# A change to a kernel

A Trainium2 kernel in Tile. Each change is traced through the code before it is run; then its result is given, and at the end why.

## The inputs

From the reference program:

~~~python
D_MODEL = 1024
BATCH = 1
SEQ = 256
DEPTH = 2
N_A = DEPTH // 2
N_B = DEPTH - N_A
POOL_WINDOWS = (2, 4, 8, 16)
POOL_GROUPS = len(POOL_WINDOWS)
GC = D_MODEL // POOL_GROUPS
N_HEADS = 16
HEAD_DIM = D_MODEL // N_HEADS
D_FF = 4 * D_MODEL
Q_BLOCK = 128
EPS = 1e-6
DEPTH_2 = 1
D_MIX = D_MODEL
D_CONV = D_MIX // 2
D_ATTN = D_MIX - D_CONV
CONV_WIDTH = 3
CONV_GROUPS = 8
HEAD_DIM_2 = 64
V_DIM = 2 * HEAD_DIM_2
N_HEADS_2 = D_ATTN // V_DIM
Q_WIDTH = N_HEADS_2 * 2 * HEAD_DIM_2
D_IN = 3 * D_CONV + 2 * Q_WIDTH + N_HEADS_2 * V_DIM
N_EXPERT_GROUPS = 4
EXPERTS_PER_GROUP = 8
TOP_K = 2
D_EXPERT = D_MODEL // 2
_drawn_inputs = setup_inputs
def setup_inputs(seed=0):
    out = dict(first_inputs(seed))
    for name, value in second_inputs(seed + 1).items():
        if name != "x":
            out[name + "_2"] = value
    return out
def setup_inputs(seed=0):
    import zlib
    import numpy as np
    out = dict(_drawn_inputs(seed))
    spreads = {}
    factors = {'attn_norm_g_2': 3.504,
     'conv_out_g_2': 12.953,
     'q_norm_g_2': 7.354,
     'k_norm_g_2': 8.0,
     'lambda_q1_2': 6.329,
     'lambda_k1_2': 5.414,
     'lambda_q2_2': 4.479,
     'lambda_k2_2': 8.0,
     'attn_subln_g_2': 8.0,
     'ffn_norm_g_2': 4.293}
    for name, (base, spread) in spreads.items():
        noise = np.random.default_rng([zlib.crc32(name.encode()), seed]).standard_normal(out[name].shape)
        drawn = base * np.exp(spread * noise) if base else spread * noise
        out[name] = __import__('jax').numpy.asarray(drawn.astype(out[name].dtype))
    for name, factor in factors.items():
        out[name] = (out[name] * factor).astype(out[name].dtype)
    return out
~~~

## The kernel

This version passes the check below. Parts that the changes do not touch are left out, as marked.

~~~python
import math
from contextlib import ExitStack
import concourse.bass as bass
import concourse.tile as tile
from concourse import mybir
from concourse.bass import ds as ds_
from concourse._compat import with_exitstack
F32 = mybir.dt.float32
F32R = mybir.dt.float32r
BF = mybir.dt.bfloat16
I32 = mybir.dt.int32
AF = mybir.ActivationFunctionType
OP = mybir.AluOpType
AX = mybir.AxisListType
PSUM = bass.MemoryType.PSUM
T, D = 256, 1024
KT = D // 128
EPS = 1e-6
LAM_INIT = 0.8 - 0.6 * math.exp(0.0)
WINDOWS = (2, 4, 8, 16)
NRING = 5
RINGS = 3, 5, 5
CAP = 64
OVER = CAP
def dram(ap, offset, dims):
    return bass.AP(tensor=ap.tensor, offset=ap.offset + offset, ap=dims)
class Weights:
    def __init__(self, nc, ring, parts, ahead):
        self.nc, self.ring, self.parts, self.ahead = nc, ring, parts, ahead
        self.src, self.tiles, self.used, self.share = [], [], 0, False
        self.slots = [(self.piece(ring), -1)] * NRING
        self.halves, self.taken = [], 0
    def add(self, ap, a, b):
        self.src.append([(ap, a, b, 0, 2048)])
    def add_two(self, w, blocks):
        self.src.append([(w[r:r + 256, c:c + 512].rearrange("(k p) f -> p k f", p=128), 2, 512, i * 1024, 1024)
                         for i, (r, c) in enumerate(blocks)])
    def add_cols(self, w, c0):
        for h in range(2):
            self.add(w[h * 512:(h + 1) * 512, c0:c0 + 512].rearrange("(k p) f -> p k f", p=128), 4, 512)
    def add_rows(self, w, r0):
        for h in range(2):
            self.add(w[r0 + h * 256:r0 + (h + 1) * 256, :].rearrange("(k p) f -> p k f", p=128), 2, 1024)
    @staticmethod
    def piece(pool):
        return lambda: pool.tile([128, 2048], F32, name="w", tag="w")
    def grow(self, new, n):
        self.slots = [(new, -1)] * n + self.slots
        self.pump()
    def pump(self):
        while len(self.tiles) < len(self.src):
            i = min(range(len(self.slots)), key=lambda j: self.slots[j][1])
            new, last = self.slots[i]
            if last >= self.used:
                return
            t = new()
            for ap, a, b, o, n in self.src[len(self.tiles)]:
                self.nc.sync.dma_start(t[:, o:o + n].rearrange("p (a b) -> p a b", a=a), ap)
            self.slots[i] = new, len(self.tiles)
            self.tiles.append(t)
    def whole(self, i):
        return self.tiles[self.dense + i]
    def done(self, n):
        self.used += n
        self.pump()
    def split(self, pool=False):
        i = len(self.halves)
        pool = pool or self.share and i % 2
        raw = self.tiles[i // 2][:, (i % 2) * 1024:(i % 2 + 1) * 1024]
        h = self.parts.tile([128, 1024], F32R, name="wh", tag="wh")
        lo = self.parts.tile([128, 1024], F32R, name="wl", tag="wl")
        self.nc.scalar.activation(h, raw, AF.Copy)
        (self.nc.gpsimd if pool else self.nc.vector).tensor_tensor(lo, raw, h.bitcast(F32), OP.subtract)
        self.halves.append((h, lo))
        if i % 2:
            self.used += 1
            self.pump()
    def look(self, n, pool=False):
        while len(self.halves) < min(self.taken + n, 2 * self.dense):
            self.split(pool)
    def take(self):
        self.look(1)
        r = self.halves[self.taken]
        self.halves[self.taken] = None
        self.taken += 1
        self.look(self.ahead)
        return r
@with_exitstack
def tile_block(ctx, tc, x, pool_w, pool_scale, w_q, w_kv, kv_norm_g, w_o, w_up, w_down, mix_pre_g, mix_post_g,
               mlp_pre_g, mlp_post_g, attn_norm_g, w_in, conv_w, conv_out_g, q_norm_g, k_norm_g,
               lambda_q1, lambda_k1, lambda_q2, lambda_k2, attn_subln_g, w_out, ffn_norm_g,
               w_router_group, w_router_expert, w_exp_gate, w_exp_up, w_exp_down, out, stop=None, dbg=None):
    nc = tc.nc
    PE, ACT, DVE, POOL = nc.tensor, nc.scalar, nc.vector, nc.gpsimd
    ring = ctx.enter_context(tc.tile_pool(name="ring", bufs=NRING))
    con = ctx.enter_context(tc.tile_pool(name="con", bufs=1))
    st = ctx.enter_context(tc.tile_pool(name="st", bufs=1))
    ps = ctx.enter_context(tc.tile_pool(name="ps", bufs=1, space=PSUM))
    ctx.enter_context(tc.manual_schedule())
    def two_banks(name):
        return ps.tile([128, 2, 512], F32, name=name, tag="B", bufs=2)
    def bank(tag, name):
        if tag == "B":
            return two_banks(name)[:, 0]
        return ps.tile([128, 512], F32, name=name, tag=tag, bufs=4)
    def pair(tag, name):
        if tag == "B":
            t = two_banks(name)
            return [t[:, 0], t[:, 1]]
        return [bank(tag, name), bank(tag, name)]
    def mm(o, l, r, start=False, stop=False):
        PE.matmul(o, l, r, start=start, stop=stop, skip_group_check=True)
    xtok = st.tile([128, 2, D], F32, name="xtok", tag="xtok")
    for t in range(2):
        nc.sync.dma_start(xtok[:, t], x[0, t * 128:(t + 1) * 128, :])
    ds = ctx.enter_context(ExitStack())
    parts = ds.enter_context(tc.tile_pool(name="parts", bufs=6))
    W = Weights(nc, ring, parts, 4)
    W.add(pool_w[0].rearrange("g (k p) d -> p (g k) d", p=128), 8, 256)
    rows = con.tile([128, 128], F32, name="rows")
    base, n = {}, 0
    def grow(name, ap):
        nonlocal n
        k = ap.shape[0]
        base[name] = n
        nc.sync.dma_start(rows[n:n + k, :], ap)
        n += k
    grow("mix_pre", mix_pre_g.rearrange("l (k p) -> (l k) p", p=128))
    grow("scale", pool_scale[0].rearrange("(k p) -> k p", p=128))
    W.pump()
    for name, ap in (("mix_post", mix_post_g), ("mlp_pre", mlp_pre_g), ("mlp_post", mlp_post_g)):
# ... lines 132 to 134 left out
    grow("conv_g", conv_out_g[0].rearrange("(k p) -> k p", p=128))
    grow("conv_w", conv_w[0].rearrange("l (k p) -> (l k) p", p=128))
    for name, ap in (("qn", q_norm_g), ("kn", k_norm_g)):
        base[name] = n
# ... lines 139 to 142 left out
    NG = n
    def add_mlp(l):
        for g in range(9):
            if g < 8:
                W.add_cols(w_up[l], g * 512)
            if g:
                W.add_rows(w_down[l], (g - 1) * 512)
# ... lines 150 to 164 left out
    W.add_rows(w_out[0], 0)
    W.dense = len(W.src)
    we = [w[0].rearrange("g e a b -> (g e) a b") for w in (w_exp_gate, w_exp_up, w_exp_down)]
    for e in range(0, 32, 2):
# ... lines 169 to 174 left out
    act = ds.enter_context(tc.tile_pool(name="act", bufs=1))
    tmp_stack = ds.enter_context(ExitStack())
    tmp = tmp_stack.enter_context(tc.tile_pool(name="tmp", bufs=2))
    mean_d = con.tile([128, 128], F32, name="mean_d")
    DVE.memset(mean_d, 1.0 / D)
    def warm(o, src, n=3):
        for _ in range(n):
            mm(o, mean_d, src, start=True, stop=True)
    warm_in = tmp.tile([128, 512], F32, name="wi", tag="t2", bufs=6)
    DVE.memset(warm_in, 1.0)
    warm(bank("B", "warm"), warm_in, 3)
    ones = con.tile([128, 128], F32, name="ones")
    DVE.memset(ones, 1.0)
    ident = con.tile([128, 128], F32, name="ident")
    POOL.affine_select(ident, ones, pattern=[[1, 128]], compare_op=OP.is_equal, fill=0.0, base=0,
                       channel_multiplier=-1)
    first = ds.enter_context(ExitStack())
    fp = first.enter_context(tc.tile_pool(name="first", bufs=1))
    band = fp.tile([128, 4, 272], F32, name="band")
# ... lines 194 to 198 left out
    for b, m in zip(bands, (144, 128)):
        POOL.affine_select(b, b, pattern=[[0, 4], [1, m]], compare_op=OP.is_ge, fill=0.0, base=0,
                           channel_multiplier=-1)
        for g, w in enumerate(WINDOWS):
            POOL.affine_select(b[:, g], b[:, g], pattern=[[-1, m]], compare_op=OP.is_gt, fill=0.0, base=w,
                               channel_multiplier=1)
    eps = con.tile([128, 1], F32, name="eps")
    DVE.memset(eps, EPS)
    negones = con.tile([128, 128], F32, name="negones")
    DVE.memset(negones, -1.0)
    negtri = con.tile([128, 128], F32, name="negtri")
    POOL.affine_select(negtri, negones, pattern=[[-1, 128]], compare_op=OP.is_ge, fill=0.0, base=0,
                       channel_multiplier=1)
    ACT.preload_act_table_set("natural_log_exp_and_others")
    order4, order32 = con.tile([128, 4], F32, name="order4"), con.tile([128, 32], F32, name="order32")
    slots = con.tile([128, CAP], F32, name="slots")
    halves = con.tile([128, 2], F32, name="halves")
    onesb, trib = con.tile([128, 128], BF, name="onesb"), con.tile([128, 128], BF, name="trib")
    def gate_consts():
        POOL.iota(order4, pattern=[[-1, 4]], base=4, channel_multiplier=0, allow_small_or_imprecise_dtypes=True)
        POOL.iota(order32, pattern=[[-1, 32]], base=32, channel_multiplier=0, allow_small_or_imprecise_dtypes=True)
        POOL.iota(slots, pattern=[[1, CAP]], base=1, channel_multiplier=0, allow_small_or_imprecise_dtypes=True)
        DVE.memset(halves, 0.0)
        DVE.memset(halves[0:64, 0:1], 1.0)
        DVE.memset(halves[64:128, 1:2], 1.0)
        DVE.memset(onesb, 1.0)
        POOL.affine_select(trib, onesb, pattern=[[1, 128]], compare_op=OP.is_gt, fill=0.0, base=0,
                           channel_multiplier=-1)
    def wide(a, n):
        return a.unsqueeze(len(a.shape)).to_broadcast(list(a.shape) + [n])
    def gcol(name, i):
        return col[:, base[name] + i:base[name] + i + 1]
    def rsq(a, add, o, w):
        y = tmp.tile([128, 512], F32, name="ry", tag="t2", bufs=6)[:, :w]
        u = tmp.tile([128, 512], F32, name="ru", tag="t2", bufs=6)[:, :w]
        ACT.activation(y, a, AF.Ln, bias=eps if add else 0.0)
        ACT.activation(y, y, AF.Exp, scale=-0.5)
        DVE.tensor_tensor(u, y, y, OP.mult)
        DVE.scalar_tensor_tensor(u, a, add, u, op0=OP.add, op1=OP.mult)
        DVE.scalar_tensor_tensor(o, u, -3.0, y, op0=OP.add, op1=OP.mult)
    def split_act(src, scale, h, lo):
        if scale is None:
            ACT.activation(h, src, AF.Copy)
            DVE.tensor_tensor(lo, src, h.bitcast(F32), OP.subtract)
        else:
            ACT.activation(h, src, AF.Identity, scale=scale)
            DVE.scalar_tensor_tensor(lo, src, scale, h.bitcast(F32), op0=OP.mult, op1=OP.subtract)
    def three(o, wh, wl, ah, al, start, stop):
        mm(o, wh, ah, start=start)
        mm(o, wh, al)
        mm(o, wl, ah, stop=stop)
    xT = st.tile([128, KT, T], F32, name="xT")
    def new_parts():
        h = st.tile([128, KT, T], F32R, name="xh", tag="xh")
        lo = st.tile([128, KT, T], F32R, name="xl", tag="xl")
        return [h[:, k] for k in range(KT)], [lo[:, k] for k in range(KT)]
    class Post:
        def __init__(self, scale=None, c=None):
            self.banks, self.scale, self.c = [], scale, c
            self.s = tmp.tile([128, 512], F32, name="sqs", tag="sqs", bufs=1)
            self.p = None
        def square(self, bank_):
            b = len(self.banks)
            self.banks.append(bank_)
            q = self.s if b == 0 else tmp.tile([128, 512], F32, name="sq", tag="t2", bufs=6)
            for j in range(2 if self.scale or b == 3 else 1):
                w = slice(j * 256, (j + 1) * 256) if self.scale or b == 3 else slice(0, 512)
                if self.scale is None:
                    ACT.activation(q[:, w], bank_[:, w], AF.Square)
                else:
                    ACT.activation(q[:, w], bank_[:, w], AF.Square, scale=self.scale(2 * b + j))
            if b in (1, 2):
                DVE.tensor_tensor(self.s, self.s, q, OP.add)
            self.q = q
        def finish(self, gain):
            self.p = bank("B", "stat")[:, :T]
            if self.c is not None:
                mm(self.p, ident, self.c, start=True)
            for i, a in enumerate((self.s[:, :T], self.s[:, T:], self.q[:, :T], self.q[:, T:])):
                mm(self.p, mean_d, a, start=self.c is None and i == 0, stop=i == 3)
            warm(bank("B", "warm"), self.q)
            self.r, self.gain = tmp.tile([128, T], F32, name="rb", tag="rb", bufs=2), gain
            rsq(self.p, 0.0 if self.c is not None else EPS, self.r, T)
        def new_x(self, nxt):
            h, lo, g = nxt
            s = tmp.tile([128, 512], F32, name="xs", tag="xs", bufs=1)
            for k in range(KT + 1):
                if k < KT:
                    t = tmp.tile([128, T], F32, name="xt", tag="xt", bufs=2)
                    DVE.scalar_tensor_tensor(t, self.banks[k // 2][:, (k % 2) * 256:(k % 2 + 1) * 256], self.gain(k),
                                             self.r, op0=OP.mult, op1=OP.mult)
                    DVE.tensor_tensor(xT[:, k], xT[:, k], t, OP.add)
                    ACT.activation(h[k], xT[:, k], AF.Identity, scale=g(k))
                if k:
                    DVE.scalar_tensor_tensor(lo[k - 1], xT[:, k - 1], g(k - 1), h[k - 1].bitcast(F32), op0=OP.mult,
# ... lines 294 to 298 left out
        def x_square(self, s, b):
            q = s if b == 0 else tmp.tile([128, 512], F32, name="xq", tag="t2", bufs=6)
            ACT.activation(q.rearrange("p (a t) -> p a t", a=2), xT[:, 2 * b:2 * b + 2], AF.Square)
            if b:
                POOL.tensor_tensor(s, s, q, OP.add)
    def x_stat_end(s, tag="B"):
        p = bank(tag, "xstat")[:, :T]
        mm(p, mean_d, s[:, :T], start=True)
        mm(p, mean_d, s[:, T:], stop=True)
        return p
    def proj(xh, xl, tag="B", stagger=None):
        b = pair(tag, "pj")
        def piece(s, h, lo, js):
            for kk in range(2):
                k = 2 * s + kk
                for w, a in ((h, xh), (lo, xh), (h, xl)):
                    for j in js:
                        c = kk * 512 + j * 128
                        mm(b[j // 2][:, (j % 2) * 256:(j % 2 + 1) * 256], w[:, c:c + 128], a[k],
                           start=k == 0 and j % 2 == 0 and w is h and a is xh, stop=k == 7 and a is xl)
        for s in range(2 if stagger else 4):
            piece(s, *W.take(), range(4))
            yield None
        if stagger:
            two = [W.take(), W.take()]
            for i in range(2):
                for s in (2, 3):
                    if s == 3:
                        stagger(None, i)
                    piece(s, *two[s - 2], (2 * i, 2 * i + 1))
                stagger(b[i], i)
        yield b
    def run(gen):
        r = None
        for r in gen:
            pass
        return r
    def mlp(xh, xl, xs, l, nxt):
        acc = [bank("A", "acc") for _ in range(4)]
        uh, ul = [None] * 8, [None] * 8
        c = tmp.tile([128, T], F32, name="cadd", tag="cadd", bufs=1)
        def up(g):
            b = run(proj(xh, xl))
            uh[g] = act.tile([128, 4, T], F32R, name="uh", tag="uh", bufs=2)
            ul[g] = act.tile([128, 4, T], F32R, name="ul", tag="ul", bufs=2)
            for i in range(2):
                r = tmp.tile([128, 512], F32, name="relu", tag="t2", bufs=6)
                u = tmp.tile([128, 512], F32, name="usq", tag="t2", bufs=6)
                ACT.activation(r, b[i], AF.Relu)
                DVE.tensor_tensor(u, r, r, OP.mult)
                v = u.rearrange("p (a t) -> p a t", a=2)
                split_act(v, None, uh[g][:, 2 * i:2 * i + 2], ul[g][:, 2 * i:2 * i + 2])
        def down_piece(g, s, h, lo, js):
            for j in js:
                o = acc[j // 2][:, (j % 2) * 256:(j % 2 + 1) * 256]
                three(o, h[:, j * 128:(j + 1) * 128], lo[:, j * 128:(j + 1) * 128], uh[g][:, s], ul[g][:, s],
                      g == 0 and s == 0 and j % 2 == 0, g == 7 and s == 3)
        up(0)
        for g in range(8):
            if g < 7:
                up(g + 1)
            if g == 1:
                p = x_stat_end(xs)
                t = tmp.tile([128, T], F32, name="xt", tag="xt", bufs=2)
                DVE.tensor_scalar(t, p, EPS, None, op0=OP.add)
                DVE.scalar_tensor_tensor(c, t, EPS, t, op0=OP.mult, op1=OP.mult)
            last = g == 7
            for s in range(2 if last else 4):
                h, lo = W.take()
                down_piece(g, s, h, lo, range(8))
        two = [W.take(), W.take()]
        P = Post(c=c)
        for b in range(4):
            for js in ((2 * b, 2 * b + 1),) if b < 3 else ((6,), (7,)):
                for s in (2, 3):
                    down_piece(7, s, *two[s - 2], js)
            P.square(acc[b])
        P.finish(lambda k: post[:, 16 + 8 * l + k:17 + 8 * l + k])
        return P.new_x(nxt)
    ms = con.tile([128, 2], F32, name="ms")
    r0 = con.tile([128, 2], F32, name="r0")
    for t in range(2):
        sq0 = act.tile([128, D], F32, name="sq0", tag="uh", bufs=2)
        ACT.activation(sq0, xtok[:, t], AF.Square, scale=1.0 / 32, accum_out=ms[:, t:t + 1])
    for t, b in enumerate(bands):
        DVE.scalar_tensor_tensor(b[:, :, 0:128], ident[:, None, :].to_broadcast([128, 4, 128]), 0.5, b[:, :, 0:128],
# ... lines 385 to 395 left out
    col = con.tile([128, NG], F32, name="col")
    col0 = con.tile([128, 24], F32, name="col0")
# ... lines 398 to 402 left out
    def pooled(g):
        b = bank("A", "pool")
        for j in range(2):
            f = slice((2 * g + j) * 128, (2 * g + j + 1) * 128)
            o = b[:, j * 256:(j + 1) * 256]
            mm(o[:, 0:144], xtok[:, 0, f], band[:, g, 0:144], start=j == 0)
            mm(o[:, 128:256], xtok[:, 1, f], band[:, g, 144:272], stop=True)
        return b
    bs = [pooled(g) for g in range(4)]
    for k in range(0, KT, 2):
        src = [bs[k // 2][:, j * 256:(j + 1) * 256] for j in range(2)]
# ... lines 414 to 421 left out
    P = Post(lambda k: col0[:, 16 + k:17 + k])
    W.ahead = 0
# ... lines 424 to 436 left out
    post = con.tile([128, 40], F32, name="post")
    for i, nm in enumerate(("mix_post", "mlp_post")):
        DVE.tensor_scalar(post[:, i * 16:(i + 1) * 16], col[:, base[nm]:base[nm] + 16], -0.5, None, op0=OP.mult)
    DVE.tensor_tensor(post[:, 0:8], post[:, 0:8], col[:, base["scale"]:base["scale"] + 8], OP.mult)
# ... lines 441 to 444 left out
    W.ahead = 4
    xh, xl = new_parts()
    xs = P.new_x((xh, xl, lambda k: gcol("mlp_pre", k)))
    lamrows = tmp.tile([128, 512], F32, name="lamrows", tag="t2", bufs=6)[:, :256].rearrange("p (a b) -> p a b", a=4)
    for i, ap in enumerate((lambda_q1, lambda_k1, lambda_q2, lambda_k2)):
        nc.sync.dma_start(lamrows[:, i], dram(ap, 0, [[0, 128], [1, 64]]))
    wr = con.tile([128, KT, 36], F32, name="wr")
# ... lines 452 to 457 left out
    lam = con.tile([128, 4], F32, name="lam")
    prod = tmp.tile([128, 512], F32, name="prod", tag="t2", bufs=6)[:, :128].rearrange("p (a b) -> p a b", a=2)
# ... lines 460 to 466 left out
    kvh, kvl = new_parts()
    xs = mlp(xh, xl, xs, 0, (kvh, kvl, lambda k: gcol("kv", k)))
    if stop == "mlp0":
        nc.sync.dma_start(dbg, xT)
        return
    at_stack = ds.enter_context(ExitStack())
    at = at_stack.enter_context(tc.tile_pool(name="at", bufs=1))
    V = st.tile([128, 2, D], F32, name="V", tag="xtok")
    def proj_tok(xh, xl, tag):
        b = pair(tag, "pv")
        for s in range(4):
            h, lo = W.take()
            for kk in range(2):
                k = 2 * s + kk
                c = slice(kk * 512, (kk + 1) * 512)
                for w, a in ((h, xh), (lo, xh), (h, xl)):
                    for t in range(2):
                        mm(b[t], a[k][:, t * 128:(t + 1) * 128], w[:, c], start=k == 0 and w is h and a is xh,
                           stop=k == 7 and a is xl)
            yield None
        yield b
    v0 = run(proj_tok(kvh, kvl, "B"))
    p = x_stat_end(xs)
    r = at.tile([128, T], F32, name="r")
    rsq(p, EPS, r, T)
    qh = [t[:, k] for t in [act.tile([128, 4, T], F32R, name="qh", tag="uh", bufs=2) for _ in range(2)] for k in range(4)]
    ql = [t[:, k] for t in [act.tile([128, 4, T], F32R, name="ql", tag="ul", bufs=2) for _ in range(2)] for k in range(4)]
    for k in range(KT):
        split_act(xT[:, k], gcol("mix_pre", 8 + k), qh[k], ql[k])
    v1 = run(proj_tok(kvh, kvl, "A"))
    rt = bank("B", "rt")
    for t in range(2):
        PE.transpose(rt[:, t * 128:(t + 1) * 128], r[:, t * 128:(t + 1) * 128], ident)
    rcol = at.tile([128, 2], F32, name="rcol")
    DVE.tensor_scalar(rcol, rt[:, 0:256:128], -0.5, None, op0=OP.mult)
    for i, b in enumerate((v0, v1)):
        for t in range(2):
            ACT.activation(V[:, t, i * 512:(i + 1) * 512], b[t], AF.Identity, scale=rcol[:, t:t + 1])
    kT = at.tile([128, KT, T], F32, name="kT")
    qT = [at.tile([128, 4, T], F32, name="qT", bufs=2) for _ in range(2)]
    r2 = r[:, None, :].to_broadcast([128, 2, T])
    def evac_scaled(b, dst, f):
        for i in range(2):
            DVE.scalar_tensor_tensor(dst[:, 2 * i:2 * i + 2], b[i].rearrange("p (a t) -> p a t", a=2), f, r2,
                                     op0=OP.mult, op1=OP.mult)
    evac_scaled(run(proj(kvh, kvl, "A")), kT[:, 0:4], -0.5)
    evac_scaled(run(proj(kvh, kvl, "A")), kT[:, 4:8], -0.5)
    evac_scaled(run(proj(qh, ql, "A")), qT[0], -0.0625)
    oh, ol = new_parts()
    zb, eb, sb = {}, {}, {}
    def s0(i):
# ... lines 518 to 524 left out
        eb[i] = at.tile([128, 2, 384], F32, name="e", tag="e", bufs=3)
        sb[i] = at.tile([128, 2, 384], F32, name="sp", tag="sp", bufs=2)
        ACT.activation(eb[i], z, AF.Abs)
        ACT.activation(eb[i], eb[i], AF.Exp, scale=-1.0)
        ACT.activation(eb[i], eb[i], AF.Ln, bias=1.0)
        DVE.scalar_tensor_tensor(sb[i], z, 0.0, eb[i], op0=OP.max, op1=OP.add)
        diag_zero(sb[i])
    def diag_zero(a):
        for h in range(2):
            d = a[:, h].rearrange("p (b t) -> p b t", b=3)[:, 0:3:2]
            POOL.affine_select(d, d, pattern=[[0, 2], [1, 128]], compare_op=OP.is_gt, fill=0.0, base=0,
                               channel_multiplier=-1)
    def s1(i):
        for h in range(2):
            mm(zb[i][:, h, 0:384], negtri, sb[i][:, h])
            mm(zb[i][:, h, 128:256], negones, sb[i][:, h, 256:384], stop=True)
        ACT.activation(eb[i], zb[i][:, :, 0:384], AF.Exp)
        diag_zero(eb[i])
    def s2(i, o):
        for t in range(2):
            for h in range(2):
                c = (2 * i + h) * 64
                mm(o[h * 64:(h + 1) * 64, t * 128:T], V[:, t, c:c + 64], eb[i][:, h, t * 256:(256, 384)[t]],
                   start=t == 0, stop=t == 1)
        split_act(o, None, oh[i], ol[i])
    wo = [None, None]
    def wo_step(g, s, js=(0, 1)):
        if s == 0:
            wo[g] = pair("A", "wo")
        h, lo = W.take() if js[0] == 0 else wo_step.held
        wo_step.held = h, lo
        for i in js:
            for kk in range(2):
                for j in range(2):
                    c = kk * 512 + (2 * i + j) * 128
                    three(wo[g][i][:, j * 256:(j + 1) * 256], h[:, c:c + 128], lo[:, c:c + 128], oh[2 * s + kk],
                          ol[2 * s + kk], s == 0 and kk == 0 and j == 0, s == 3 and kk == 1)
    q1 = proj(qh, ql, "A")
    s0(0)
    s0(1)
    next(q1)
    for i in range(KT):
# ... lines 567 to 576 left out
        if i >= 1:
            if i == 7:
                ob = two_banks("o67")
            s2(i - 1, bank("A", "o")[:, :T] if i < 7 else ob[:, 0, :T])
        if i + 2 < KT:
            s0(i + 2)
# ... lines 583 to 588 left out
    P = Post()
# ... lines 590 to 594 left out
    P.square(wo[1][1])
    at_stack.close()
    P.finish(lambda k: post[:, 8 + k:9 + k])
    xh, xl = new_parts()
    xs = P.new_x((xh, xl, lambda k: gcol("mlp_pre", 8 + k)))
    if stop == "mix1":
        nc.sync.dma_start(dbg, xT)
        return
    anh, anl = new_parts()
    xs = mlp(xh, xl, xs, 1, (anh, anl, lambda k: gcol("attn", k)))
    if stop == "mlp1":
        nc.sync.dma_start(dbg, xT)
        return
    a2_stack, aq_stack = ds.enter_context(ExitStack()), ds.enter_context(ExitStack())
    a2 = a2_stack.enter_context(tc.tile_pool(name="a2", bufs=1))
    aq = aq_stack.enter_context(tc.tile_pool(name="aq", bufs=1))
    r = a2.tile([128, T], F32, name="r")
    c2 = a2.tile([128, T], F32, name="c2")
    c22 = c2[:, None, :].to_broadcast([128, 2, T])
    rr2 = a2.tile([128, T], F32, name="rr2")
    rsq2 = rr2[:, None, :].to_broadcast([128, 2, T])
    tcol = aq.tile([128, 4], F32, name="tcol")
    rq = aq.tile([128, 2, 8], F32, name="rq")
    blk2 = aq.tile([128, 2], F32, name="blk2")
    V2 = aq.tile([128, 2, 512], F32, name="V2")
    qn = aq.tile([128, 4, T], F32, name="qn")
    kn = aq.tile([128, 4, T], F32, name="kn")
    cs = a2.tile([128, 4, T], F32, name="cs")
    u = a2.tile([128, 4, T + 2], F32, name="u")
    yc = a2.tile([128, 4, T], F32, name="yc")
    ct = a2.tile([128, 4, T], F32, name="ct")
    mixh = [t[:, k] for t in [act.tile([128, 4, T], F32R, name="mh", tag="uh", bufs=2) for _ in range(2)]
            for k in range(4)]
    mixl = [t[:, k] for t in [act.tile([128, 4, T], F32R, name="ml", tag="ul", bufs=2) for _ in range(2)]
            for k in range(4)]
    def norm_square(src, w):
        q = tmp.tile([128, 512], F32, name="gq", tag="t2", bufs=6)[:, :w]
        ACT.activation(q, src, AF.Square)
        return q
    def norm_apply(src, stat, add, gain, dst, w):
        rr = tmp.tile([128, 512], F32, name="rr", tag="t2", bufs=6)[:, :w]
        if add is None:
            rsq(stat, EPS, rr, w)
        else:
            a = tmp.tile([128, 512], F32, name="ga", tag="t2", bufs=6)[:, :w]
            DVE.tensor_tensor(a.rearrange("p (a t) -> p a t", t=T), stat.rearrange("p (a t) -> p a t", t=T), add, OP.add)
            rsq(a, 0.0, rr, w)
        n = w // len(gain)
        for i, g in enumerate(gain):
            DVE.scalar_tensor_tensor(dst[i], src[:, i * n:(i + 1) * n], g, rr[:, i * n:(i + 1) * n], op0=OP.mult,
                                     op1=OP.mult)
    def flat(a):
        return a.rearrange("p a t -> p (a t)")
    def normed(b, dst, g):
        q = [norm_square(b[i], 512) for i in range(2)]
        for i in range(2):
            yield
            st_ = bank("A", "gstat")
            mm(st_, blk, q[i], start=True, stop=True)
            norm_apply(b[i], st_, c22, [g], [flat(dst[:, 2 * i:2 * i + 2])], 512)
        yield
    hs = {}
    def h0(h):
# ... lines 658 to 662 left out
        for c in range(2):
            mm(z[:, c, 0:128], identb, maskb)
            mm(z[:, c, 256:384], identb, maskb, stop=True)
        m = aq.tile([128, 4, 2], F32, name="m", tag="m", bufs=2)
        rh = rq[:, :, 2 * h:2 * h + 2]
        DVE.tensor_reduce(m[:, 0], z[:, :, 0:128], axis=AX.X, op=OP.max, negate=True)
        DVE.tensor_reduce(m[:, 1], z[:, :, 128:384], axis=AX.X, op=OP.max, negate=True)
        DVE.tensor_tensor(m[:, 0:2], m[:, 0:2], rh, OP.mult)
        pr = aq.tile([128, 2, 384], F32, name="pr", tag="pr", bufs=2)
        for c in range(2):
            for t, w in enumerate((slice(0, 128), slice(128, 384))):
                ACT.activation(pr[:, c, w], z[:, c, w], AF.Exp, bias=m[:, t, c:c + 1], scale=rh[:, t, c:c + 1],
                               accum_out=m[:, 2 + t, c:c + 1])
        DVE.reciprocal(m[:, 2:4], m[:, 2:4])
# ... lines 677 to 681 left out
    def h1(h):
        z, pr = hs[h]
        for i in range(3):
            PE.transpose(z[:, 0, i * 128:(i + 1) * 128], pr[:, 0, i * 128:(i + 1) * 128], ident)
        aT = aq.tile([128, 384], F32, name="aT", tag="aT", bufs=2)
        ACT.activation(aT, z[:, 0, :384], AF.Copy)
        hs[h] = z, aT
    def h2(h):
        z, aT = hs[h]
        o = z[:, 1, 0:T]
        c = slice(h * 128, (h + 1) * 128)
        mm(o, V2[:, 0, c], aT[:, 0:256], start=True)
        mm(o[:, 128:256], V2[:, 1, c], aT[:, 256:384], stop=True)
        hs[h] = z, norm_square(o, T)
    def h3(h):
        z, q = hs[h]
        st_ = z[:, 0, 0:T]
        mm(st_, mean_v, q, start=True, stop=True)
        y = tmp.tile([128, T], F32, name="yo", tag="xt", bufs=2)
        norm_apply(z[:, 1, 0:T], st_, None, [g2[:, 2:3]], [y], T)
        split_act(y, None, mixh[4 + h], mixl[4 + h])
    def conv_u(b):
        for i in range(2):
            DVE.tensor_tensor(u[:, 2 * i:2 * i + 2, 2:], b[i].rearrange("p (a t) -> p a t", a=2),
                              cs[:, 2 * i:2 * i + 2], OP.mult)
    def conv_y(j):
        o = (yc, cs, ct)[j]
        for k in range(4):
            ACT.activation(o[:, k], u[:, k, j:j + T], AF.Identity, scale=gcol("conv_w", 4 * j + k))
        if j:
            POOL.tensor_tensor(yc, yc, o, OP.add)
    def conv_gate(b):
        for i in range(2):
            v = flat(yc[:, 2 * i:2 * i + 2])
            DVE.tensor_tensor(v, v, b[i], OP.mult)
        return [norm_square(flat(yc[:, 2 * i:2 * i + 2]), 512) for i in range(2)]
    def conv_out(b, q, i):
        mm(b[i], blk, q[i], start=True, stop=True)
        norm_apply(flat(yc[:, 2 * i:2 * i + 2]), b[i], c22, [g2[:, 3 + 2 * i + j:4 + 2 * i + j] for j in range(2)],
                   [yc[:, 2 * i + j] for j in range(2)], 512)
        for j in range(2):
            split_act(yc[:, 2 * i + j], None, mixh[2 * i + j], mixl[2 * i + j])
    pq, pk = proj(anh, anl, "B"), proj(anh, anl, "B")
    pv = proj_tok(anh, anl, "A")
    pc, px, pb = [proj(anh, anl, "A") for _ in range(3)]
    def steps(g, n=1):
        for _ in range(n):
            q = next(g)
        return q
    W.share = True
    steps(pk, 4)
    p = x_stat_end(xs, "A")
    rsq(p, EPS, r, T)
    DVE.tensor_scalar(c2, p, EPS, EPS, op0=OP.add, op1=OP.mult)
    DVE.scalar_tensor_tensor(rr2, r, 0.25, r, op0=OP.mult, op1=OP.mult)
    blk = a2.tile([128, 128], F32, name="blk")
    DVE.memset(blk, 0.0)
    for h in range(2):
        DVE.memset(blk[h * 64:(h + 1) * 64, h * 64:(h + 1) * 64], 1.0 / 64)
    mean_v = aq.tile([128, 128], F32, name="mean_v")
    DVE.memset(mean_v, 1.0 / 128)
    identb = aq.tile([128, 128], BF, name="identb")
    DVE.tensor_copy(identb, ident)
    maskb = aq.tile([128, 128], BF, name="maskb")
    DVE.memset(maskb, 0.0)
    POOL.affine_select(maskb, maskb, pattern=[[-1, 128]], compare_op=OP.is_ge, fill=-1.0e30, base=0,
                       channel_multiplier=1)
    g2 = a2.tile([128, 8], F32, name="g2")
    DVE.tensor_scalar(g2[:, 0:1], gcol("qn", 0), 0.125, None, op0=OP.mult)
    DVE.tensor_scalar(g2[:, 1:2], gcol("kn", 0), -0.5, None, op0=OP.mult)
    DVE.tensor_scalar(g2[:, 2:3], gcol("subln", 0), -0.5 * (1.0 - LAM_INIT), None, op0=OP.mult)
    DVE.tensor_scalar(g2[:, 3:7], col[:, base["conv_g"]:base["conv_g"] + 4], -0.5, None, op0=OP.mult)
    DVE.memset(blk2, 0.0)
    for h in range(2):
        DVE.memset(blk2[h * 64:(h + 1) * 64, h:h + 1], 1.0 / 64)
    POOL.memset(u[:, :, 0:2], 0.0)
    kb = steps(pk)
    nk = normed(kb, kn, g2[:, 1:2])
    steps(nk)
    steps(pq, 2)
    steps(nk)
    steps(pq)
    steps(nk)
    qb = steps(pq, 2)
    sq = []
    for i in range(2):
        sq.append(norm_square(qb[i], 512))
        ACT.activation(flat(qn[:, 2 * i:2 * i + 2]), qb[i], AF.Identity, scale=g2[:, 0:1])
    gate_consts()
    steps(pv)
    rt = bank("A", "rt")
    for i, a in enumerate((r, c2)):
# ... lines 774 to 777 left out
    rcol = aq.tile([128, 2], F32, name="rcol")
    DVE.tensor_scalar(rcol, tcol[:, 0:2], -0.5, None, op0=OP.mult)
    qs = bank("A", "qs")
    for t in range(2):
        for j in range(4):
            o = t * 8 + 2 * j
            mm(qs[:, o:o + 2], sq[j // 2][:, (j % 2) * 256 + t * 128:(j % 2) * 256 + (t + 1) * 128], blk2, start=True,
               stop=True)
    qa = aq.tile([128, 2, 8], F32, name="qa")
    for t in range(2):
        DVE.tensor_scalar(qa[:, t], qs[:, t * 8:(t + 1) * 8], tcol[:, 2 + t:3 + t], None, op0=OP.add)
    rsq(flat(qa), 0.0, flat(rq), 16)
    DVE.tensor_scalar(rq, rq, -0.5, None, op0=OP.mult)
    steps(pv)
    h0(0)
    steps(pv)
    h0(1)
    vb = steps(pv, 2)
    for t in range(2):
        ACT.activation(V2[:, t], vb[t], AF.Identity, scale=rcol[:, t:t + 1])
    steps(pc)
    h1(0)
    steps(pc)
    h2(0)
    h1(1)
    steps(pc)
    h3(0)
    h2(1)
    cb = steps(pc, 2)
    h3(1)
    for i in range(2):
        DVE.tensor_tensor(cs[:, 2 * i:2 * i + 2], cb[i].rearrange("p (a t) -> p a t", a=2), rsq2, OP.mult)
    steps(px)
    h0(2)
    steps(px)
    h0(3)
    steps(px)
    xb = steps(px, 2)
    h1(2)
    conv_u(xb)
    steps(pb)
    h2(2)
    h1(3)
    conv_y(0)
    steps(pb)
    h3(2)
    h2(3)
    conv_y(1)
    steps(pb)
    h3(3)
    conv_y(2)
    bb = steps(pb, 2)
    cq = conv_gate(bb)
    for name in ("xh", "xl"):
        W.grow(lambda n=name: st.tile([128, KT, T], F32R, name="w", tag=n).bitcast(F32).rearrange("p k t -> p (k t)"), 1)
    ob = [two_banks("wout") for _ in range(2)]
    def out_piece(s, h, lo, ts=(0, 1)):
        k = (4 + s) % 8
        for t in ts:
            f = slice(t * 128, (t + 1) * 128)
            for w, a in ((h, mixh), (lo, mixh), (h, mixl)):
                for i in range(2):
                    mm(ob[t][:, i], a[k][:, f], w[:, i * 512:(i + 1) * 512], start=s == 0 and w is h and a is mixh,
                       stop=s == 7 and a is mixl)
    xk = st.tile([128, 2, D], F32, name="xk", tag="xtok")
    def x_tokens(t, i):
        b = bank("A", "xkb")
        for k in range(4):
            PE.transpose(b[:, k * 128:(k + 1) * 128], xT[:, 4 * i + k, t * 128:(t + 1) * 128], ident)
        ACT.activation(xk[:, t, i * 512:(i + 1) * 512], b, AF.Copy)
    aq_stack.close()
    right = ctx.enter_context(ExitStack())
    def open_ring(i):
        pool = right.enter_context(tc.tile_pool(name=f"ring{i}", bufs=RINGS[i], side="right", reuse_waits="tile"))
        W.grow(W.piece(pool), RINGS[i])
    open_ring(0)
    out_piece(0, *W.take())
    x_tokens(0, 0)
    conv_out(bb, cq, 0)
    out_piece(1, *W.take())
    x_tokens(0, 1)
    conv_out(bb, cq, 1)
    out_piece(2, *W.take())
    x_tokens(1, 0)
    out_piece(3, *W.take())
    x_tokens(1, 1)
    a2_stack.close()
    tmp_stack.close()
    open_ring(1)
    hT = st.tile([128, KT, T], F32, name="hT", tag="xT")
    lg = bank("A", "lg")
    tr = {}
    def h_add(t):
        for i in range(2):
            w = slice(i * 512, (i + 1) * 512)
            DVE.tensor_tensor(xk[:, t, w], xk[:, t, w], ob[t][:, i], OP.add)
    def h_transpose(t, i):
        b = bank("A", "ht")
        for k in range(4):
            PE.transpose(b[:, k * 128:(k + 1) * 128], xk[:, t, i * 512 + k * 128:i * 512 + (k + 1) * 128], ident)
        dst, src = hT[:, 4 * i:4 * i + 4, t * 128:(t + 1) * 128], b.rearrange("p (k f) -> p k f", k=4)
        if i:
            ACT.activation(dst, src, AF.Copy)
        else:
            DVE.tensor_copy(dst, src)
    def logits(t):
        for k in range(KT):
            mm(lg[:, t * 36:(t + 1) * 36], hT[:, k, t * 128:(t + 1) * 128], wr[:, k], start=t == 0 and k == 0, stop=k == 7)
    four = [W.take() for _ in range(4)]
    for s in range(4):
        out_piece(4 + s, *four[s], (0,))
    h_add(0)
    for s in range(4):
        out_piece(4 + s, *four[s], (1,))
        if s in (1, 2):
            h_transpose(0, s - 1)
    h_add(1)
    if stop == "h2":
        nc.sync.dma_start(dbg, xk)
        return
    ds.close()
    mo = ctx.enter_context(tc.tile_pool(name="mo", bufs=1, reuse_waits="tile"))
    open_ring(2)
    def small(name, *shape):
        return mo.tile([128] + list(shape), F32, name=name)
# ... lines 903 to 907 left out
    scr = mo.tile([128, D], F32, name="scr", tag="yl")
    for t in range(2):
        ACT.activation(scr, xk[:, t], AF.Square, accum_out=sm[:, t:t + 1])
    L = small("L", 2, 36)
# ... lines 912 to 916 left out
    def first_max(vals, n, order, o, mx, tmp_):
        DVE.tensor_reduce(mx, vals, axis=AX.X, op=OP.max)
        DVE.tensor_tensor(o, vals, wide(mx, n), OP.is_equal)
        DVE.tensor_tensor(o, o, order[:, None, :].to_broadcast([128, 2, n]), OP.mult)
        DVE.tensor_reduce(tmp_, o, axis=AX.X, op=OP.max)
        DVE.tensor_tensor(o, o, wide(tmp_, n), OP.is_equal)
    t2 = small("t2", 2)
    em = small("em", 2, 32)
    o4 = small("o4", 2, 4)
    s1_, s2_ = small("s1_", 2, 32), small("s2_", 2, 32)
    m1, m2 = small("m1", 2), small("m2", 2)
    first_max(Lg, 4, order4, oh4, m, t2)
    DVE.tensor_scalar(o4, oh4, 2.0e30, -1.0e30, op0=OP.mult, op1=OP.add)
    DVE.tensor_tensor(em.rearrange("p t (g e) -> p t g e", g=4), Le.rearrange("p t (g e) -> p t g e", g=4), wide(o4, 8),
                      OP.min)
    first_max(em, 32, order32, s1_, m1, t2)
    DVE.scalar_tensor_tensor(em, s1_, -3.0e30, em, op0=OP.mult, op1=OP.add)
    first_max(em, 32, order32, s2_, m2, t2)
    sel = mo.tile([128, 2, 32], BF, name="sel")
    DVE.tensor_tensor(sel, s1_, s2_, OP.add)
    rkp = bank("A", "rank")
    for t in range(2):
        o = rkp[:, t * 32:(t + 1) * 32]
        mm(o, trib, sel[:, t], start=t == 0, stop=t == 0)
        if t:
            mm(o, onesb, sel[:, 0], stop=True)
    for t in range(2):
        mm(rkp[:, 64:96], onesb, sel[:, t], stop=t == 1)
    rk = small("rk", 2, 32)
    DVE.scalar_tensor_tensor(rk, rkp[:, 0:64].rearrange("p (t e) -> p t e", t=2), 1.0, sel, op0=OP.add, op1=OP.mult)
    OHT, XG, CSL, YS = {}, {}, {}, {}
    def onehot(q):
        o = mo.tile([128, 2, 4, CAP], F32, name="oh", tag="oh", bufs=2)
        for t in range(2):
            DVE.tensor_tensor(o[:, t], slots[:, None, :].to_broadcast([128, 4, CAP]), wide(rk[:, t, 4 * q:4 * q + 4], CAP),
                              OP.is_equal)
        OHT[q] = o
    def gather(q):
        o = OHT[q].rearrange("p t e c -> p t (e c)")
        XG[q] = st.tile([128, KT, 256], F32, name="xg", tag="xT")
        for k in range(0, KT, 2):
# ... lines 958 to 962 left out
            for j in range(2):
                dst, src, g = XG[q][:, k + j], b[:, j * 256:(j + 1) * 256], gcol("ffn", k + j)
                if j:
                    DVE.tensor_scalar(dst, src, g, None, op0=OP.mult)
                else:
                    ACT.activation(dst, src, AF.Identity, scale=g)
    ms, rr, u = sm[:, 0:2], sm[:, 2:4], sm[:, 4:6]
    DVE.tensor_scalar(ms, ms, 1.0 / D, EPS, op0=OP.mult, op1=OP.add)
    ACT.activation(rr, ms, AF.Ln)
    ACT.activation(rr, rr, AF.Exp, scale=-0.5)
    DVE.tensor_tensor(u, rr, rr, OP.mult)
    DVE.tensor_tensor(u, u, ms, OP.mult)
# ... lines 975 to 981 left out
    DVE.tensor_tensor(m2, m2, rr, OP.mult)
    ACT.activation(e4, d4, AF.Exp)
    ACT.activation(m2, m2, AF.Exp)
    ACT.preload_act_table(AF.Silu)
    DVE.tensor_reduce(gt, e4, axis=AX.X, op=OP.add)
    DVE.reciprocal(gt, gt)
    DVE.tensor_scalar(m1, m2, 1.0, None, op0=OP.add)
# ... lines 989 to 1001 left out
    cmi = mo.tile([128, 1], I32, name="cmi")
    DVE.tensor_reduce(cmax, rkp[:, 64:96], axis=AX.X, op=OP.max)
    DVE.tensor_copy(cmi, cmax)
    def slot_side(p):
# ... lines 1006 to 1011 left out
        ot = mo.tile([128, T], F32R, name="ot", tag="ot", bufs=2)
        ACT.activation(ot, b[:, :T], AF.Copy)
        c = mo.tile([128, 4], F32, name="cs", tag="cs", bufs=2)
# ... lines 1015 to 1017 left out
    def first_products(p, i):
        q, o = p // 2, (p % 2) * 128
        b = bank("A", "gu")
        for h in range(2):
            w = [W.whole(12 * p + 4 * i + 2 * h + j) for j in range(2)]
            for kk in range(4):
                k = 4 * h + kk
                for j in range(2):
                    mm(b[j * 64:(j + 1) * 64], XG[q][:, k, o + j * 64:o + (j + 1) * 64], w[j][:, kk * 512:(kk + 1) * 512],
                       start=k == 0, stop=k == 7)
            W.done(2)
        return b
    def hidden(p, g, u):
        s = mo.tile([128, 512], F32, name="silu", tag="silu")
        ACT.activation(s, g, AF.Silu, scale=CSL[p][2])
        DVE.scalar_tensor_tensor(s, s, CSL[p][1], u, op0=OP.mult, op1=OP.mult)
        return s
    def down_products(p, s):
# ... lines 1036 to 1038 left out
        sT = mo.tile([128, 4, 128], F32, name="sT", tag="sT")
# ... lines 1040 to 1051 left out
        yh = mo.tile([128, D], F32R, name="yh", tag="yh")
        yl = mo.tile([128, D], F32R, name="yl", tag="yl")
# ... lines 1054 to 1058 left out
    NP = 16
    def combine(p):
        for t in range(2):
            for i in range(2):
                for j in range(2):
                    mm(acc[t][:, i], CSL[p][0][:, t * 128:(t + 1) * 128], YS[p][j][:, i * 512:(i + 1) * 512],
                       start=p == 0 and j == 0, stop=p == NP - 1 and j == 1)
# ... lines 1066 to 1078 left out
    res = st.tile([128, 2, D], F32, name="res", tag="xT")
# ... lines 1080 to 1084 left out
    with tc.If(over > OVER):
        with tc.tile_pool(name="ov", bufs=1) as ov:
            rest = ov.tile([128, 2, 32], F32, name="rest")
            DVE.tensor_scalar(rest, rk, float(CAP), None, op0=OP.is_gt)
            DVE.tensor_tensor(rest, rest, comb, OP.mult)
            hn = ov.tile([128, 2, D], F32, name="hn")
            hnT = ov.tile([128, KT, T], F32, name="hnT")
# ... lines 1092 to 1099 left out
            number = ov.tile([128, 1], F32, name="number")
            DVE.memset(number, 32.0)
            with tc.For_i(0, 32, 1) as e:
                pick = ov.tile([128, 32], F32, name="pick")
                ce = ov.tile([128, 2], F32, name="ce")
                DVE.tensor_scalar(pick, order32, number, None, op0=OP.is_equal)
                for t in range(2):
                    o = ov.tile([128, 32], F32, name="picked", tag="picked", bufs=2)
# ... lines 1108 to 1110 left out
                for w, k, n in ((we[0], 8, 512), (we[1], 8, 512), (we[2], 4, 1024)):
                    wt.append(ov.tile([128, k, n], F32, name="ow", tag="ow", bufs=3))
                    nc.sync.dma_start(wt[-1], w[ds_(e, 1)].rearrange("o (k p) f -> p (o k) f", p=128))
                for t in range(2):
# ... lines 1115 to 1119 left out
                    s = ov.tile([128, 512], F32, name="os", tag="os", bufs=2)
# ... lines 1121 to 1125 left out
                    sT = ov.tile([128, 512], F32, name="osT", tag="osT", bufs=2)
# ... lines 1127 to 1135 left out
_INS = ["x", "pool_w", "pool_scale", "w_q", "w_kv", "kv_norm_g", "w_o", "w_up", "w_down", "mix_pre_g", "mix_post_g",
# ... lines 1137 to 1139 left out
def kernel(**inputs):
# ... lines 1141 to 1145 left out
    for name in _INS:
        a = np.ascontiguousarray(inputs[name])
        arrays[f"in_{name}"] = a
        args.append(nc.dram_tensor(f"in_{name}", a.shape, mybir.dt.from_np(a.dtype), kind="ExternalInput").ap())
    out = nc.dram_tensor("out", (1, T, D), F32, kind="ExternalOutput").ap()
# ... lines 1151 to 1155 left out
~~~

## The check

Each version is built for the chip and then run in the instruction-level simulator with its race detector on. The run must end, and the outputs must be finite and agree with the reference within bounds. A version can fail by a data race, a semaphore race, a deadlock, NaN or inf, wrong values, a read of memory that it has not written, or a refusal by the build. The simulator fills memory that was never written with NaN and refuses most reads of bytes that still belong to an earlier tile. Tile gives a tile its slot at its first write; tiles of one tag take their slots in the order in which the code first writes them, while other ready work may be reordered; a deadlock over slots is found when the kernel is built. The race detector takes semaphore waits and drains, with what follows from them, as order. Queue order serves between TensorE's matmuls and transposes, except in the row-tile case below; on another engine it does not order a compute instruction's write after an earlier compute instruction's read, whatever the distance. It also counts as data races, when nothing orders them, two engines on one PSUM bank and 32-partition quadrant, reads included; two matmuls from different row tiles of one tiling mode into one bank and quadrant; and two Pool instructions in which different Q7 cores both read or both write the same 16 partitions, the cores being counted from each operand's start partition. A wait on an engine's compute instruction covers its earlier compute instructions. Most reads of SBUF or PSUM bytes last written under another tensor's name are refused, padding included.

## Change 1, to the kernel above

~~~diff
--- before.py
+++ after.py
@@ -228,14 +228,16 @@
         return a.unsqueeze(len(a.shape)).to_broadcast(list(a.shape) + [n])
     def gcol(name, i):
         return col[:, base[name] + i:base[name] + i + 1]
+    def newton(a, add, y, u, o):
+        DVE.tensor_tensor(u, y, y, OP.mult)
+        DVE.scalar_tensor_tensor(u, a, add, u, op0=OP.add, op1=OP.mult)
+        DVE.scalar_tensor_tensor(o, u, -3.0, y, op0=OP.add, op1=OP.mult)
     def rsq(a, add, o, w):
         y = tmp.tile([128, 512], F32, name="ry", tag="t2", bufs=6)[:, :w]
         u = tmp.tile([128, 512], F32, name="ru", tag="t2", bufs=6)[:, :w]
         ACT.activation(y, a, AF.Ln, bias=eps if add else 0.0)
         ACT.activation(y, y, AF.Exp, scale=-0.5)
-        DVE.tensor_tensor(u, y, y, OP.mult)
-        DVE.scalar_tensor_tensor(u, a, add, u, op0=OP.add, op1=OP.mult)
-        DVE.scalar_tensor_tensor(o, u, -3.0, y, op0=OP.add, op1=OP.mult)
+        newton(a, add, y, u, o)
     def split_act(src, scale, h, lo):
         if scale is None:
             ACT.activation(h, src, AF.Copy)
@@ -622,7 +624,6 @@
     cs = a2.tile([128, 4, T], F32, name="cs")
     u = a2.tile([128, 4, T + 2], F32, name="u")
     yc = a2.tile([128, 4, T], F32, name="yc")
-    ct = a2.tile([128, 4, T], F32, name="ct")
     mixh = [t[:, k] for t in [act.tile([128, 4, T], F32R, name="mh", tag="uh", bufs=2) for _ in range(2)]
             for k in range(4)]
     mixl = [t[:, k] for t in [act.tile([128, 4, T], F32R, name="ml", tag="ul", bufs=2) for _ in range(2)]
@@ -705,25 +706,39 @@
             DVE.tensor_tensor(u[:, 2 * i:2 * i + 2, 2:], b[i].rearrange("p (a t) -> p a t", a=2),
                               cs[:, 2 * i:2 * i + 2], OP.mult)
     def conv_y(j):
-        o = (yc, cs, ct)[j]
         for k in range(4):
-            ACT.activation(o[:, k], u[:, k, j:j + T], AF.Identity, scale=gcol("conv_w", 4 * j + k))
-        if j:
-            POOL.tensor_tensor(yc, yc, o, OP.add)
-    def conv_gate(b):
-        for i in range(2):
+            w, src = gcol("conv_w", 4 * j + k), u[:, k, j:j + T]
+            if j == 0:
+                ACT.activation(yc[:, k], src, AF.Identity, scale=w)
+            else:
+                DVE.scalar_tensor_tensor(yc[:, k], src, w, yc[:, k], op0=OP.mult, op1=OP.add)
+    def conv_gate(b, i):
+        if b is None:
+            if i == 0:
+                h3(3)
+        else:
             v = flat(yc[:, 2 * i:2 * i + 2])
-            DVE.tensor_tensor(v, v, b[i], OP.mult)
-        return [norm_square(flat(yc[:, 2 * i:2 * i + 2]), 512) for i in range(2)]
-    def conv_out(b, q, i):
-        mm(b[i], blk, q[i], start=True, stop=True)
-        norm_apply(flat(yc[:, 2 * i:2 * i + 2]), b[i], c22, [g2[:, 3 + 2 * i + j:4 + 2 * i + j] for j in range(2)],
-                   [yc[:, 2 * i + j] for j in range(2)], 512)
+            DVE.tensor_tensor(v, v, b, OP.mult)
+            cq.append(norm_square(v, 512))
+    def conv_out(i):
+        b = bb[i]
+        mm(b, blk, cq[i], start=True, stop=True)
+        a, y, u = [tmp.tile([128, 512], F32, name="cn", tag="t2", bufs=6) for _ in range(3)]
+        DVE.tensor_tensor(a.rearrange("p (a t) -> p a t", t=T), b.rearrange("p (a t) -> p a t", t=T), c22, OP.add)
+        ACT.activation(y, a, AF.Ln)
+        ACT.activation(y, y, AF.Exp, scale=-0.5)
+        yield
+        newton(a, 0.0, y, u, u)
         for j in range(2):
-            split_act(yc[:, 2 * i + j], None, mixh[2 * i + j], mixl[2 * i + j])
+            k = 2 * i + j
+            DVE.scalar_tensor_tensor(yc[:, k], yc[:, k], g2[:, 3 + k:4 + k], u[:, j * T:(j + 1) * T], op0=OP.mult,
+                                     op1=OP.mult)
+            split_act(yc[:, k], None, mixh[k], mixl[k])
+        yield
     pq, pk = proj(anh, anl, "B"), proj(anh, anl, "B")
     pv = proj_tok(anh, anl, "A")
-    pc, px, pb = [proj(anh, anl, "A") for _ in range(3)]
+    cq = []
+    pc, px, pb = proj(anh, anl, "A"), proj(anh, anl, "A"), proj(anh, anl, "A", conv_gate)
     def steps(g, n=1):
         for _ in range(n):
             q = next(g)
@@ -819,15 +834,12 @@
     h2(2)
     h1(3)
     conv_y(0)
+    conv_y(1)
     steps(pb)
     h3(2)
     h2(3)
-    conv_y(1)
-    steps(pb)
-    h3(3)
     conv_y(2)
-    bb = steps(pb, 2)
-    cq = conv_gate(bb)
+    bb = steps(pb)
     for name in ("xh", "xl"):
         W.grow(lambda n=name: st.tile([128, KT, T], F32R, name="w", tag=n).bitcast(F32).rearrange("p k t -> p (k t)"), 1)
     ob = [two_banks("wout") for _ in range(2)]
@@ -845,21 +857,25 @@
         for k in range(4):
             PE.transpose(b[:, k * 128:(k + 1) * 128], xT[:, 4 * i + k, t * 128:(t + 1) * 128], ident)
         ACT.activation(xk[:, t, i * 512:(i + 1) * 512], b, AF.Copy)
-    aq_stack.close()
     right = ctx.enter_context(ExitStack())
     def open_ring(i):
         pool = right.enter_context(tc.tile_pool(name=f"ring{i}", bufs=RINGS[i], side="right", reuse_waits="tile"))
         W.grow(W.piece(pool), RINGS[i])
+    co = [conv_out(0), conv_out(1)]
+    out_piece(0, *W.take())
+    steps(co[0])
+    aq_stack.close()
     open_ring(0)
-    out_piece(0, *W.take())
+    out_piece(1, *W.take())
+    steps(co[1])
     x_tokens(0, 0)
-    conv_out(bb, cq, 0)
-    out_piece(1, *W.take())
+    two = [W.take(), W.take()]
+    steps(co[0])
     x_tokens(0, 1)
-    conv_out(bb, cq, 1)
-    out_piece(2, *W.take())
+    out_piece(2, *two[0])
     x_tokens(1, 0)
-    out_piece(3, *W.take())
+    steps(co[1])
+    out_piece(3, *two[1])
     x_tokens(1, 1)
     a2_stack.close()
     tmp_stack.close()
~~~

### Trace

1. Hunks in order.
 - `newton` is factored out of `rsq`, with the same three DVE instructions.
 - `ct` is dropped from `a2`, which frees 4 KiB per partition.
 - `conv_y` accumulates in place on `yc` with DVE instead of ACT plus Pool. `conv_gate` becomes a `stagger` callback that also runs `h3(3)`. `conv_out` becomes a two-stage generator with three `t2` tiles named `cn`. `cq` now starts as an empty list that `conv_gate` fills, and `pb` is built with `conv_gate`.
 - The call sequence has three `steps(pb)` instead of four, with `conv_y(1)` moved earlier.
 - The tail moves `aq_stack.close()` and `open_ring(0)` later, interleaves `co[0]` and `co[1]`, and takes two weight halves together.

2. `newton`: in `rsq` the operands are unchanged. `conv_out` calls `newton(a, 0.0, y, u, u)`, so the third instruction is `u = (u - 3)*y` with out equal to in0. Both accesses use the same pattern, element by element. It has two SBUF tensor inputs, so by the Trainium skill the engine's second read port is taken and no split-half 2-port mode applies; the overlap hazard described for that mode does not arise. The result is -2/sqrt(a), and `g2[:, 3+k]` carries the -0.5.

3. Generator count for `pb`. With `stagger`, `proj` yields after s=0 and after s=1, then does the rest and yields `b`: three yields. The code calls `steps(pb)` after `conv_u`, again after `conv_y(1)`, and `bb = steps(pb)`. The third returns `b`, a list of two banks. No StopIteration arises.

4. Third trip of `pb` by hand. Two halves are taken. For i=0: piece(2, columns 0,1); `stagger(None, 0)` runs `h3(3)`; piece(3, columns 0,1); `stagger(b[0], 0)`. For i=1: piece(2, columns 2,3); `stagger(None, 1)` does nothing; piece(3); `stagger(b[1], 1)`. Starts happen only at k=0, so j=0 clears the bits of b[0] and j=2 those of b[1], both in the first trip. Could `h3(3)`'s start clear a partial sum? It writes `z[:, 0, 0:T]`, held in `hs[3]`, while `b` is two `"A"` tiles; two live tiles do not share a bank. `z[:, 1]`, which `h3` then reads, is another bank. The allocation line of `z` in `h0` is left out, but `hs` holds it live until here.

5. Does `conv_gate` see a finished `yc`? `conv_y(0)` and `conv_y(1)` precede the second step, and `conv_y(2)` precedes the third. For j=0, ACT writes all four `yc[:, k]`; j=1,2 read those on DVE, so every `yc` byte is written before it is read. The taps read `u[:, k, j:j+256]` inside the 258 columns; columns 0 and 1 come from `POOL.memset(u[:, :, 0:2], 0.0)`, the others from `conv_u(xb)`, which runs before. In `conv_y` the name `u` is still the `a2` tile; the later rebinding `ms, rr, u = ...` comes after the last call.

6. Legality of the new DVE accumulate: SBUF tensors, an fp32 `[128,1]` pointer `w`, all from partition 0. `is_A` needs different start quadrants, which is not so here. The ACT-to-DVE and DVE-to-DVE dependences through `yc` are ordinary tile accesses, inside no critical section, so Tile's tracking makes the waits. The Pool adds that went held no separate manual wait.

7. `t2` slots: six. First writes near the end are q for head 3 (`h2(3)`), then `ry`, `ru`, `rr` of `h3(3)`, then cq0, cq1, a0, y0, a1, y1, u0, u1. Is there a moment with seven live? After `steps(co[1])` the live ones are a0, y0, a1, y1; cq0 and cq1 were last read by the two `mm(b, blk, cq[i], ...)`. u0 is first written in the second stage of `co[0]`, six first-writes after cq0, whose matmul is already issued. u1 takes cq1's place likewise. a1 falls on head 3's `ru`, and y1 on its `rr`, both last read in `h3(3)`. Allocation at the call instead would give a0, y0, u0, a1, y1, u1, with y1 on cq0, also released. The rotation leaves no cycle.

8. PSUM tag `"A"`, four banks: px takes two, pb two, then `x_tokens` takes four. `x_tokens(0,0)` and `(0,1)` fall on px's banks, last read by `conv_u`. `x_tokens(1,0)` needs b[0], last read by `a = b + c22` in the first stage of `co[0]`, issued earlier. `x_tokens(1,1)` needs b[1], last read in the first stage of `co[1]`, also earlier. The second stages touch no PSUM. `bb[i]` is overwritten by the stat matmul only after `conv_gate` has read it, and that write-after-read is a tracked tile access.

9. `parts`, six slots per tag, `W.ahead = 4`. In `pb`, after the second take, halves s2, s3 and four ahead are present: six. The newest replaces the half of s=1, whose matmuls were issued a step before. In the tail, `two` holds w_out halves 2 and 3 with 4 to 7 ahead, again six, and half 7 replaces half 1, used by `out_piece(1, ...)` above. Then `four` adds no split since `look` is capped at `2 * self.dense`. With eight `out_piece` calls consuming the last eight halves, each take is used in order: 0, 1, 2, 3, then 4 to 7.

10. Data for `out_piece(s)`: k is 4, 5, 6, 7 for s of 0 to 3, written by `h3(0..3)`; `h3(3)` was inside `pb`, so mixh[7] exists. k of 0 to 3 come from the second stages of `co[0]` and `co[1]`, both before `four`. Each `co` is advanced exactly twice and has two yields. `ob` takes both tag `"B"` tiles after the third step of `pb`, hence after `h3(2)` and `h3(3)`.

11. Pool closing: `aq` is the last left-side stack still open when closed. `conv_out` uses `blk`, `g2`, `c22`, `yc` from `a2`, `cn` tiles from `tmp`, mix tiles from `act`; none from `aq`. `a2_stack.close()` and `tmp_stack.close()` come after the last `steps(co[1])`. `open_ring(0)` still follows the `aq` close, so peak space does not grow; `ct` reduces it.

12. Later growth of the ring: the first take of `out_piece(0)` now precedes `open_ring(0)`. `pump` reuses a slot only if `last < self.used`, that is, after its split is issued, so the sync queue's waits refer only to earlier work. `grow` puts fresh slots with -1 first; the order of the loaded sources is still `len(self.tiles)`. `whole(i)` indexes by source, independent of slot.

13. Values: the statistic, the `c22` addition, Ln without bias and Exp at -0.5 match the former `norm_apply` path; the third tap is now added in one DVE instruction, a rounding difference only.

14. Weighing: no fault was found. The riskiest new access is u0's write into a `t2` slot across the yield, closed by `mm(b, blk, cq[i], start=True, stop=True)` standing in the first stage. The next riskiest is the two-half hold, closed by `bufs=6` against 2 + 4. The forecast is a pass; some doubt remains over builder behaviour in slot release and pool closing.

Verdict before the run: it passes the check (chance of passing: 88 in 100).

### Result

The version passed the check.

## Why change 1 passed

A near version deadlocked:

~~~text
DeadlockException: Deadlock detected!
Tile wout_6778 (needed by I-6790, InstMatmult from kernel.py::112) is waiting for a slot of tag 'B' of pool 'ps' (bufs=2); all of that tag's slots are held by wout_6777, z2_6522.
If the tiles on a line above must be live at the same time, raise bufs= for their tag or give some of them another tag.
  line 1165, in kernel: with tile.TileContext(nc) as tc:
~~~

From that version to this one:

~~~diff
--- before.py
+++ after.py
@@ -714,5 +714,8 @@
                 DVE.scalar_tensor_tensor(yc[:, k], src, w, yc[:, k], op0=OP.mult, op1=OP.add)
     def conv_gate(b, i):
-        if b is not None:
+        if b is None:
+            if i == 0:
+                h3(3)
+        else:
             v = flat(yc[:, 2 * i:2 * i + 2])
             DVE.tensor_tensor(v, v, b, OP.mult)
@@ -862,5 +865,4 @@
     out_piece(0, *W.take())
     steps(co[0])
-    h3(3)
     aq_stack.close()
     open_ring(0)
~~~

It holds because both `"B"` slots are free when the output projection first writes. `two_banks` gives the tag `bufs=2`, and `ob = [two_banks("wout") for _ in range(2)]` needs both. `out_piece(0, ...)` writes `ob[0]` and then `ob[1]`, and each takes a slot at its first write. Head 3's score tile, kept in `hs[3]`, must therefore have had its last read by then. That read is in `h3(3)`, in `norm_apply(z[:, 1, 0:T], ...)`. Here `conv_gate(None, 0)` calls it inside the third trip of `pb`, before any `wout` write.

The near version called `h3(3)` after `out_piece(0, *W.take())` and `steps(co[0])`. Its message has `wout_6778` waiting while `wout_6777` and `z2_6522` hold the tag. `z2_6522` is likely head 3's tile, since `h0`'s allocating line is left out. The matmul that needed the slot thus preceded, in code order, the reads that would free it. The two versions differ only in this placement.

The deciding rule is two slots for the tag, each given at first write and freed only after the last access, under `tc.manual_schedule()`, where TensorE issues its instructions in the order written, so a write that waits for a slot holds up the later matmul of `h3(3)`. The two slots stand in the code's `bufs=2` and in the message; that a slot is given at the first write is stated under "The check".

On a chip. No chip run of this version is shown, and a pass in the simulator leaves that open.

The trace in hindsight. Step 10 decided it: `ob` takes both `"B"` tiles "after the third step of `pb`, hence after `h2(3)` and `h3(3)`". It does not say that the other order would deadlock, and step 14 ranks the `t2` and `parts` rotations above it. The recounts stand: three yields of `pb`, six first writes from cq0 to u0, six halves against `bufs=6`. One count in step 9 is false: the last eight halves feed twelve `out_piece` calls, not eight, because each of halves 4 to 7 is used in two calls; the order of the takes is as the step says. Step 13 is incomplete: it names "the third tap", but j=1 and j=2 both go through DVE. Step 4 takes the score tile's banks from a left-out line of `h0`, and says so. The pass settles the doubts about slot release and pool closing for this build.

To carry over. When a change moves the last reader of a tile across the first write of a tag that needs all its `bufs`, list the holders at that first write and check that each holder's last read stands earlier in the code.
